# A change to a kernel

A Trainium2 kernel in Tile. Each change is traced through the code before it is run; then its result is given, and at the end why.

## The inputs

From the reference program:

~~~python
D_MODEL = 1024
BATCH = 1
SEQ = 128
DEPTH = 2
DEC_BATCH = 1
DEC_SEQ = 512
PAST_LEN = 128
GRID_W = 64
MLA_HEADS = 6
MLA_NOPE = 64
MLA_ROPE = 32
MLA_DV = 64
MLA_KV_RANK = 128
DIFF_HEADS = 6
DIFF_DH = 32
DIFF_DV = 2 * DIFF_DH
FOURIER_GROUPS = 4
FOURIER_GROUP_W = 64
FOURIER_WIDTH = FOURIER_GROUPS * FOURIER_GROUP_W
MIX_WIDTH = MLA_HEADS * MLA_DV + DIFF_HEADS * DIFF_DV + FOURIER_WIDTH
D_FF = 2816
CONV_W = 3
ROPE_BASE = 10000.0
Q_BLOCK = 128
EPS = 1e-6
MLA_SCALE = (MLA_NOPE + MLA_ROPE) ** -0.5
DIFF_SCALE = DIFF_DH ** -0.5
_MLA_Q_END = MLA_HEADS * (MLA_NOPE + MLA_ROPE)
_CKV_END = _MLA_Q_END + MLA_KV_RANK
_KROPE_END = _CKV_END + MLA_ROPE
_DQ_END = _KROPE_END + DIFF_HEADS * 2 * DIFF_DH
_DK_END = _DQ_END + DIFF_HEADS * 2 * DIFF_DH
_DV_END = _DK_END + DIFF_HEADS * DIFF_DV
IN_COLS = _DV_END + FOURIER_WIDTH
IN_SPLITS = (_MLA_Q_END, _CKV_END, _KROPE_END, _DQ_END, _DK_END, _DV_END)
kernel_name = "hybrid_mla_diffattn_fnet_prefix_dit_step"
~~~

The reference program's inputs, by name, type and shape:

~~~text
x_prompt: float32 [1, 128, 1024]
x_sample: float32 [1, 512, 1024]
c: float32 [1, 1024]
cache_mla_ckv: float32 [1, 2, 128, 128]
cache_mla_krope: float32 [1, 2, 128, 32]
cache_diff_k: float32 [1, 2, 128, 6, 64]
cache_diff_v: float32 [1, 2, 128, 6, 64]
c_ctx: float32 [1024]
w_ada: float32 [2, 1024, 6144]
b_ada: float32 [2, 6144]
g_mix_norm: float32 [2, 1024]
g_ffn_norm: float32 [2, 1024]
w_in: float32 [2, 1024, 2144]
g_kv_norm: float32 [2, 128]
w_uk: float32 [2, 128, 384]
w_uv: float32 [2, 128, 384]
lam_q1: float32 [2, 32]
lam_k1: float32 [2, 32]
lam_q2: float32 [2, 32]
lam_k2: float32 [2, 32]
g_diff_subln: float32 [2, 64]
w_out: float32 [2, 1024, 1024]
w_up: float32 [2, 1024, 5632]
w_conv: float32 [2, 3, 5632]
w_down: float32 [2, 2816, 1024]
g_final: float32 [1024]
~~~

## The kernel

This version passes the check below. Parts that the changes do not touch are left out, as marked.

~~~python
import itertools
import math
from contextlib import ExitStack, contextmanager
import numpy as np
import concourse.bass as bass
import concourse.tile as tile
from concourse import mybir
from concourse.masks import make_identity
from concourse._compat import with_exitstack
F32 = mybir.dt.float32
F32R = mybir.dt.float32r
BF16 = mybir.dt.bfloat16
AF = mybir.ActivationFunctionType
ALU = mybir.AluOpType
AX = mybir.AxisListType
DRAM = bass.MemoryType.DRAM
PSUM = bass.MemoryType.PSUM
P = 128
L = 2
D = 1024
NC_TOK = 128
NL_TOK = 512
# ... lines 23 to 35 stand in the diff
@with_exitstack
def backbone_kernel(ctx: ExitStack, tc: tile.TileContext, A, O):
    nc = tc.nc
    gp = ctx.enter_context(tc.tile_pool(name="gp", bufs=1))
    dp = ctx.enter_context(tc.tile_pool(name="dp", bufs=1, space=DRAM))
    gps = ctx.enter_context(tc.tile_pool(name="gps", bufs=1, space=PSUM))
    def tpt(nm):
        return gps.tile([P, 512], F32, name=nm, tag="tp", bufs=2)
    def const(name, shape):
        t = gp.tile(shape, F32, name="c_" + name)
        nc.sync.dma_start(out=t, in_=A[name])
        return t
    scT = const("condT", [P, NK, 2])
    nc.scalar.activation(out=scT, in_=scT, func=AF.Silu)
    bada = const("b_ada", [P, L, 48])
    gmix = const("g_mix", [P, L, NK])
    ident = gp.tile([P, P], F32, name="ident")
    make_identity(nc, ident)
    ones = gp.tile([P, 1], F32, name="ones")
    nc.vector.memset(ones, 1.0)
    onesr = gp.tile([1, P], F32, name="onesr")
    nc.vector.memset(onesr, 1.0)
    nhalf = gp.tile([P, 16], F32, name="nhalf")
    nc.vector.memset(nhalf, -0.5)
    mods = gp.tile([P, L, 48, 2], F32, name="mods")
    gain = gp.tile([P, L, 2, NK, 2], F32, name="gain")
    C = {}
    def late_consts(tmp):
        lam = tmp("lamv")[:, :L * 128].rearrange("p (l a d) -> p l a d", l=L, a=4)
        nc.sync.dma_start(out=lam, in_=A["lam"])
        for nm, sh in (("cos", [P, NL_TOK]), ("sin", [P, NL_TOK]), ("perm", [P, P]),
                       ("sel", [P, 2]), ("scv", [P, 1]), ("g_sub", [P, L]), ("g_kv", [P, L]),
                       ("g_ffn", [P, L, NK]), ("g_fin", [P, NK])):
            C[nm] = const(nm, sh)
        lamt = tmp("lamt")[:, :L * 64].rearrange("p (l a d) -> p l a d", l=L, a=2)
        nc.vector.tensor_tensor(out=lamt, in0=lam[:, :, 0::2, :], in1=lam[:, :, 1::2, :], op=ALU.mult)
        lams = gp.tile([P, L, 2], F32, name="lams")
        nc.vector.tensor_reduce(out=lams, in_=lamt, axis=AX.X, op=ALU.add)
        nc.scalar.activation(out=lams, in_=lams, func=AF.Exp)
        neglam = gp.tile([P, L], F32, name="neglam")
        nc.vector.tensor_tensor(out=neglam, in0=lams[:, :, 1], in1=lams[:, :, 0], op=ALU.subtract)
        gs = gp.tile([P, L], F32, name="gs")
        for l in range(L):
            li = 0.8 - 0.6 * math.exp(-0.3 * l)
            nc.vector.tensor_scalar(out=neglam[:, l:l + 1], in0=neglam[:, l:l + 1], scalar1=-li, scalar2=None,
                                    op0=ALU.add)
            nc.vector.tensor_scalar(out=gs[:, l:l + 1], in0=C["g_sub"][:, l:l + 1], scalar1=1.0 - li, scalar2=None,
                                    op0=ALU.mult)
        C["neglam"], C["gs"] = neglam, gs
    @contextmanager
    def later(n):
        p = tc.cur_priority
        tc.cur_priority = p + n
        yield
        tc.cur_priority -= n
    def hi_lo(hi, lo, src, lo_eng=None):
        nc.scalar.copy(out=hi, in_=src)
# ... lines 93 to 100 stand in the diff
        hi_lo(hi[:, :n], lo[:, :n], raw[:, :n], lo_eng)
        return hi, lo
    def on(c):
        return nc.gpsimd if c == "P" else nc.vector
    def mm3(out, lh, ll, rh, rl, first, last):
        nc.tensor.matmul(out, lhsT=lh, rhs=rh, start=first, stop=False)
# ... lines 107 to 114 stand in the diff
        nc.scalar.activation(out=t, in_=t, func=AF.Silu)
        return t
    def ada_dve(l, j, wt, scond, junk):
        nc.sync.dma_start(out=wt, in_=A["w_adaT"][l, j])
        for c in range(2):
            nc.vector.tensor_tensor_reduce(
                out=junk, in0=wt, in1=scond[:, c], op0=ALU.mult, op1=ALU.add,
                scale=1.0, scalar=0.0, accum_out=mods[:, l, j, c:c + 1])
        nc.vector.tensor_scalar(out=mods[:, l, j], in0=mods[:, l, j], scalar1=bada[:, l, j:j + 1], scalar2=None,
                                op0=ALU.add)
    def ada_pool(l, j, wt, scond, prod):
        nc.sync.dma_start(out=wt, in_=A["w_adaT"][l, j])
        for c in range(2):
            nc.gpsimd.tensor_tensor(out=prod[:, c], in0=wt, in1=scond[:, c], op=ALU.mult)
            nc.scalar.activation(out=prod[:, c], in_=prod[:, c], func=AF.Copy, accum_out=mods[:, l, j, c:c + 1])
        nc.vector.tensor_scalar(out=mods[:, l, j], in0=mods[:, l, j], scalar1=bada[:, l, j:j + 1], scalar2=None,
                                op0=ALU.add)
    def ada_pe(j, wt, t):
        nc.sync.dma_start(out=wt, in_=A["w_ada0"][j])
        for k in range(NK):
            nc.tensor.matmul(t, lhsT=wt[:, 128 * k:128 * k + 128], rhs=scT[:, k], start=k == 0, stop=k == NK - 1)
        nc.vector.tensor_scalar(out=mods[:, 0, j], in0=t, scalar1=bada[:, 0, j:j + 1], scalar2=None, op0=ALU.add)
    def make_gain(l, n, k0=0, k1=NK):
        g = gmix if n == 0 else C["g_ffn"]
        for c in range(2):
            nc.vector.scalar_tensor_tensor(
                out=gain[:, l, n, k0:k1, c], in0=mods[:, l, 24 * n + 8 + k0:24 * n + 8 + k1, c], scalar=1.0,
                in1=g[:, l, k0:k1], op0=ALU.add, op1=ALU.mult)
    SEG = ((0, 128, 0), (LO, 512, 1))
    def rstd_bcast(sq, rhs, n, width, pool, eps=None, lat=None):
        pc, pl = tpt("rsc"), (lat or tpt)("rsl")
        for i in range(5):
            c0 = 0 if i == 0 else LO + 128 * (i - 1)
            nc.tensor.matmul(pc[:, 256 + n * i:256 + n * i + n], lhsT=sq[:, c0:c0 + 128], rhs=rhs, start=True, stop=True)
        ms = pool.tile([P, 10], F32, name="ms", tag="ms")
        if eps is None:
            nc.vector.tensor_scalar(out=ms[:, :5 * n], in0=pc[:, 256:256 + 5 * n], scalar1=1.0 / width, scalar2=EPS,
                                    op0=ALU.mult, op1=ALU.add)
        else:
            nc.vector.scalar_tensor_tensor(out=ms[:, :5 * n], in0=pc[:, 256:256 + 5 * n], scalar=1.0 / width, in1=eps,
                                           op0=ALU.mult, op1=ALU.add)
        rs = pool.tile([P, 10], F32, name="rs", tag="rs")
        nc.gpsimd.tensor_tensor(out=rs[:, :5 * n], in0=ms[:, :5 * n], in1=nhalf[:, :5 * n], op=ALU.pow)
        rb = pool.tile([P, 642], F32, name="rb", tag="t640")
        for i0, i1 in ((0, 1), (1, 5)):
            nc.vector.tensor_copy(
                rb[:, 128 * i0:128 * i1].rearrange("p (a b) -> p a b", b=128 // n),
                rs[:, n * i0:n * i1].unsqueeze(2).to_broadcast([P, n * (i1 - i0), 128 // n]))
            for i in range(i0, i1):
                o = pc[:, 0:128] if i == 0 else pl[:, 128 * (i - 1):128 * i]
                nc.tensor.matmul(o, lhsT=rb[:, 128 * i:128 * i + 128], rhs=ident, start=True, stop=True)
        return pc[:, 0:128], pl
    def sumsq(acc, xm, m, pool, o, w, eng=None):
# ... lines 168 to 170 left out
        sq = pool.tile([P, 642], F32, name="sq", tag="t640")
        nc.scalar.activation(out=sq[:, o:o + w], in_=xm[:, o:o + w], func=AF.Square)
        if m < NK - 1:
            (eng or nc.gpsimd).tensor_tensor(out=acc[:, o:o + w], in0=acc[:, o:o + w], in1=sq[:, o:o + w], op=ALU.add)
        return sq
    def stats(hf, bd, sqs, pool):
        pc = tpt("rsh")
        toks = ((0, LO, bd - 128), (bd, bd + 128, TW - 128))[hf]
        for i, c0 in enumerate(toks):
            for n, q in enumerate(sqs):
# ... lines 181 to 183 left out
        nc.vector.tensor_scalar(out=ms[:, :3], in0=pc[:, 400:403], scalar1=1.0 / D, scalar2=EPS,
                                op0=ALU.mult, op1=ALU.add)
        rs = pool.tile([P, 10], F32, name="rs", tag="rs")
        nc.gpsimd.tensor_tensor(out=rs[:, :3], in0=ms[:, :3], in1=nhalf[:, :3], op=ALU.pow)
        rb = pool.tile([P, 642], F32, name="rb", tag="t640")
        nc.vector.tensor_copy(rb[:, :384].rearrange("p (a b) -> p a b", b=128),
                              rs[:, :3].unsqueeze(2).to_broadcast([P, 3, 128]))
        for i, n in enumerate((128, 128, bd - LO - 128 if hf == 0 else TW - bd - 256)):
            nc.tensor.matmul(pc[:, 128 * i:128 * i + n], lhsT=rb[:, 128 * i:128 * i + 128], rhs=ident[:, 128 - n:128],
                             start=True, stop=True)
        if hf == 0:
            return (0, 128, 0, pc[:, 0:128]), (LO, bd - LO, 1, pc[:, 128:128 + bd - LO])
        return ((bd, TW - bd, 1, pc[:, 0:TW - bd]),)
    def modulate(l, n, k, x, rb, hh, hl, pool, lo_pool=False):
        first = rb[0][0] == 0
        for t in (hh, hl):
            for z in ((0, 130) if first else (644,)):
                nc.gpsimd.memset(t[:, z:z + 2].bitcast(F32), 0.0)
        tt = pool.tile([P, 642], F32, name="nt", tag="t640")
        for o, w, c, r in rb:
            t = tt[:, o:o + w]
            nc.vector.scalar_tensor_tensor(out=t, in0=x[:, o:o + w], scalar=gain[:, l, n, k, c:c + 1],
                                           in1=r, op0=ALU.mult, op1=ALU.mult)
            sh = mods[:, l, 24 * n + k, c:c + 1]
            hi, lo = hh[:, o + 2:o + 2 + w], hl[:, o + 2:o + 2 + w]
            if lo_pool:
                nc.scalar.activation(out=t, in_=t, func=AF.Identity, bias=sh, scale=1.0)
                hi_lo(hi, lo, t, nc.gpsimd)
                continue
# ... lines 213 to 218 stand in the diff
            dk = [dp.tile([3, P, KW], F32, name=f"dk{p}_{l}") for p in range(NPAIR)]
            dq = [dp.tile([3, P, QW], F32, name=f"dq{p}_{l}") for p in range(NPAIR)]
            mq = dp.tile([6, P, 2, TW], F32, name=f"mq_{l}")
            mk = dp.tile([6, P, 2, KW], F32, name=f"mk_{l}")
            def t640(nm):
                return ap.tile([P, 642], F32, name=nm, tag="t640", bufs=T640_BUFS)
            def rtt(nm):
                return ap.tile([P, 642], F32, name=nm, tag="rt", bufs=RT_BUFS)
            def att(nm):
                return ap.tile([P, 642], F32, name=nm, tag="at", bufs=2)
            def avt(nm):
                return pp.tile([P, 512], F32, name=nm, tag="av", bufs=1)
            class Sm:
                def __init__(self, big):
                    self.big = big
                def tile(self, s, d, name, tag):
                    return self.big(name) if tag == "t640" else ap.tile(s, d, name=name, tag=tag, bufs=2)
            sm, sma = Sm(rtt), Sm(att)
            hh, hl = h_tiles(l, "n")
            def one(nm):
                return ap.tile([P, 2], F32, name=nm, tag=nm, bufs=8)
            def mmt(nm):
                return pp.tile([P, 512], F32, name=nm, tag="mm", bufs=1)
            def sct(nm):
                return pp.tile([P, 1024], F32, name=nm, tag="sc", bufs=2)
# ... lines 244 to 246 left out
            def proj(j, wide=False, mid=None, dst=None, scale=None):
                hi, lo = weight(A["w_in"][l, j], 1024, on(W_ENG[j]))
# ... lines 249 to 251 left out
                for i, (c0, w) in enumerate(PH):
                    t = pt[:, 512 * i:512 * i + 512] if wide else mmt("proj")
                    with later(0 if wide else FILL):
                        for k in range(NK):
                            r = slice(c0, c0 + w)
                            s = slice(128 * k, 128 * k + 128)
                            mm3(t[:, :w], hi[:, s], lo[:, s], hh[k][:, r], hl[k][:, r], k == 0, k == NK - 1)
                    ps.append(t[:, :w])
                    if dst is not None:
                        evac(dst, ps, scale, i)
                    if mid and i == 0:
                        next(mid, None)
                return ps
            def evac(dst, ps, scale=None, only=None):
                for i, ((o, w), s) in enumerate(zip(PH, ps)):
                    if only is not None and i != only:
                        continue
                    if scale is None:
                        nc.scalar.copy(out=dst[:, o - 2:o - 2 + w], in_=s)
                    else:
                        nc.scalar.activation(out=dst[:, o - 2:o - 2 + w], in_=s, func=AF.Copy, scale=scale)
            def rotate(x32, lat0, j, pe=False):
                raw = x32[:, lat0:lat0 + 512]
                a = rtt("ra")[:, :512]
                if pe:
                    sw = mmt("swap")
                    nc.tensor.matmul(sw, lhsT=C["perm"], rhs=raw, start=True, stop=True)
                    nc.vector.tensor_tensor(out=a, in0=sw, in1=C["sin"], op=ALU.mult)
                else:
                    nc.sync.dma_start(out=a[0:64], in_=raw[64:128])
                    nc.sync.dma_start(out=a[64:128], in_=raw[0:64])
                    on(R_ENG[j]).tensor_tensor(out=a, in0=a, in1=C["sin"], op=ALU.mult)
                b = rtt("rb2")[:, :512]
                on("V" if R_ENG[j] == "W" else "P").tensor_tensor(out=b, in0=raw, in1=C["cos"], op=ALU.mult)
                nc.gpsimd.tensor_tensor(out=x32[:, 0:512], in0=a, in1=b, op=ALU.add)
            def x32t():
                return ap.tile([P, BW], F32, name="x32", tag="x32", bufs=2)
            def diff_k(p, wide=False, ps=None, mid=None):
# ... lines 290 to 295 left out
                nc.sync.dma_start(out=x[:, 512:640], in_=A["cache_dk"][l, p])
                rotate(x, 640 + LO, 2 * p, p < PE_ROT)
                b = base()
                hi_lo(b[:, 0, :KW], b[:, 1, :KW], x[:, :KW], on(B_ENG[2 * p]))
                nc.sync.dma_start(out=dk[p][0:2].rearrange("s d n -> d s n"), in_=b[:, :, :KW].bitcast(F32))
                nc.sync.dma_start(out=dk[p][2], in_=b[:, 0, :KW].bitcast(F32))
            def diff_q(p, wide=False, ps=None, mid=None):
# ... lines 303 to 309 left out
                hi_lo(b[:, 0, :QW], b[:, 1, :QW], x[:, :QW], on(B_ENG[2 * p + 1]))
# ... lines 311 to 348 left out
            def v_split(vv, kt, src, eng=None):
                for i, t in enumerate(vv):
                    s = src[:, 128 * i:128 * i + 128].rearrange("p (e d) -> p e d", e=2)
                    hi, lo = t[:, kt, 0::3, :], t[:, kt, 1:3, :]
                    nc.scalar.copy(out=hi, in_=s)
                    (eng or nc.vector).tensor_tensor(out=lo, in0=s, in1=hi.bitcast(F32), op=ALU.subtract)
            def norm_first(before):
                get = lambda: [weight(A["w_in"][l, j], 1024) for j in range(2)]
                ws = get() if l else None
                ps = [sct("pk"), sct("pq")]
                for n in range(2 * NK):
                    hf, k = (n // NK, n % NK) if l else (n % 2, n // 2)
                    c0, w = PH[hf]
                    if l == 0 and hf == 0:
                        before(k)
                        ws = ws or get()
# ... lines 365 to 371 left out
            def diff_v():
                vv = [vvt(f"VVd{p}") for p in range(NPAIR)]
                s0, s1, s2 = sct("vps0"), sct("vps1"), avt("vps2")
                ps = [s0[:, 0:384], s0[:, 512:896], s1[:, 0:384], s1[:, 512:896], s2[:, :384]]
                for i in range(4):
                    hi, lo = weight(A["w_v"][l, i], 768)
# ... lines 378 to 393 left out
            def soft(s_in, p_out, s_out):
                nm = one("nm")[:, 0:1]
# ... lines 396 to 417 left out
            def attend(nmap, scores, vv, p, e, of, sums=None):
# ... lines 419 to 434 left out
                for half in range(2):
                    a = [block(2 * half), block(2 * half + 1)]
                    ac = block(4) if half == 1 else None
                    for b0 in (0, 2, 4):
# ... lines 439 to 447 left out
                        th = ap.tile([P, 512], F32R, name="th", tag="th", bufs=PT_BUFS)
                        tl = ap.tile([P, 512], F32R, name="tl", tag="tl", bufs=PT_BUFS)
# ... lines 450 to 489 left out
                of = ap.tile([P, TW], F32, name="of", tag="of", bufs=OF_BUFS)
# ... lines 491 to 496 left out
            def diff_end(p, of, sums):
                sq = att("dsq")
# ... lines 499 to 501 left out
                rb = rstd_bcast(sq, C["sel"], 2, 64, sma, eps, avt)
# ... lines 503 to 505 left out
            def mla_ckv(wide=False):
# ... lines 507 to 511 left out
                sq = rtt("ckvsq")
                nc.scalar.activation(out=sq, in_=x, func=AF.Square)
                rb = rstd_bcast(sq, ones, 1, P, sm)
# ... lines 515 to 521 left out
            def mla_kv(p):
                ckv = xp[1]
                wh, wl = weight(A["w_ukv"][l, p], 256, on(W_ENG[14 + p]))
# ... lines 525 to 541 left out
                for k0, n in ((0, 4), (4, 2)):
# ... lines 543 to 548 left out
                    src = t.rearrange("p (k e d) -> p k e d", e=2, d=64)
                    hi, lo = vv[p][:, k0:k0 + n, 0::3, :], vv[p][:, k0:k0 + n, 1:3, :]
# ... lines 551 to 587 left out
            def fourier(u, oh, ol):
                ta = ap.tile([P, 2, 512], F32R, name="ta", tag="x32", bufs=2)
                nc.gpsimd.dma_start(out=ta, in_=A["dft_a"])
                tb = ap.tile([P, 2, 1282], F32R, name="tb", tag="base", bufs=2)
# ... lines 592 to 598 left out
                def left(g, c):
# ... lines 600 to 614 left out
                rh = ap.tile([1, 256], F32R, name="rowh")
                rl = ap.tile([1, 256], F32R, name="rowl")
# ... lines 617 to 649 left out
            if l == 0:
# ... lines 651 to 660 left out
                junk = ap.tile([P, 2 * 642], BF16, name="junk0", tag="t640", bufs=T640_BUFS)[:, :D]
# ... lines 662 to 664 left out
                def before(k):
                    for j, eng in zip((k, 8 + k), ADA_ENG[k]):
                        tag, n, b = next(slots)
# ... lines 668 to 670 left out
                        elif eng == "V":
# ... lines 672 to 677 left out
            xp = [tc.tile_pool(name=f"ax{l}", bufs=1, side="right", reuse_waits="tile")]
            xg = xp[0]
            xp[0] = xg.__enter__()
# ... lines 681 to 686 left out
            def gate(n):
                for _ in range(min(n, len(gates))):
                    w, t = raw_tile(), mmt("ada2p")[:, :2]
                    with later(FILL):
                        ada_pe(gates.pop(0), w, t)
            z = x32t()
            nc.gpsimd.memset(z, 0.0)
            for s in range(2):
                for r, c in ((slice(64, 96), slice(512, KW)), (slice(96, 128), slice(0, 512))):
# ... lines 696 to 699 left out
            vv, of, c, g, ws = [], {}, {}, None, []
            job = {"q": diff_q, "k": diff_k, "n": mla_qnope}
            for t in SEQ[l].split():
# ... lines 703 to 708 left out
                elif a == "m":
# ... lines 710 to 712 left out
                elif a in job:
                    job[a](p, mid=m)
                elif a in "AB":
                    mla_rope(a, m)
                elif a == "K":
                    g = mla_kv(p)
                elif a == ".":
                    next(g)
                elif a == "g":
                    gate(1)
                elif a == "e":
                    diff_end(p, *c[p])
                elif a == "U":
                    u = fourier_u(m)
                elif a == "P":
                    oh, ol = h_tiles(l, "o")
                    for p in range(NPAIR):
                        put(3 + p, c[p][0], oh, ol)
                elif a == "p":
                    put(p, of[p], oh, ol)
                elif a == "F":
                    fourier(u, oh, ol)
                elif a == "w":
                    ws.append(weight(A["w_out"][l, p], 1024, on(WO_ENG[l][p])))
            xg.__exit__(None, None, None)
            return oh, ol, ws
    xspill = dp.tile([NK, P, TW], F32, name="xspill")
    def residual(x, ps, o, w, gate):
        nc.vector.scalar_tensor_tensor(out=x[:, o:o + w], in0=ps, scalar=gate, in1=x[:, o:o + w],
                                       op0=ALU.mult, op1=ALU.add)
    def x_pool(nm):
        g = tc.tile_pool(name=nm, bufs=1, side="right", reuse_waits="tile")
        p = g.__enter__()
        xs = [p.tile([P, TW], F32, name=f"x{m}_{nm}") for m in range(NK)]
        acc = lambda: p.tile([P, TW], F32, name="acc_" + nm, tag="acc")
        return xs, acc, lambda: g.__exit__(None, None, None)
    def first():
        xs, accs, close = x_pool("xin")
        class Pl:
            n = 0
            def tile(self, s, d, name, tag):
# ... lines 754 to 760 stand in the diff
            nc.sync.dma_start(out=xs[m], in_=A["xT"][m])
            sq = sumsq(acc, xs[m], m, pl, 0, TW, nc.vector)
        rb = [stats(hf, 321, [acc, sq], pl) for hf in range(2)]
# ... lines 764 to 781 stand in the diff
                scond = ada_cond(fp.tile([P, 2, D], F32, name="scond", tag="scond"))
                junk = fp.tile([P, D], BF16, name="junk", tag="junk")
                if "P" in engs:
                    prod = xpool.tile([P, 2, D], F32, name="prod", tag="prod")
                def step(n):
                    for _ in range(min(n, len(js))):
                        ll, j = js.pop(0)
                        wt = (xpool if xpool and j % 2 else fp).tile([P, D], F32, name="ada", tag="ada", bufs=ADA_BUFS)
                        if engs[j - 24:j - 23] == "P":
                            ada_pool(ll, j, wt, scond, prod)
                        else:
                            ada_dve(ll, j, wt, scond, junk)
                return step
            def load_x(m0, m1):
                for m in range(m0, m1):
# ... lines 797 to 802 stand in the diff
                if l == 0:
                    step = ada_list([(l, j) for j in range(24, 40)], wop, ADA2_ENG)
                step(ADA2_STEP[0])
                for hf, (c0, w) in enumerate(((0, 322), (322, 320))):
# ... lines 807 to 813 stand in the diff
                        for k in (3, 4, 5, 6, 7, 0, 1, 2):
                            s = slice(128 * k, 128 * k + 128)
                            mm3(t, ws[m][0][:, s], ws[m][1][:, s], oh[k][:, r], ol[k][:, r], k == 3, k == 2)
                        gt = mods[:, l, 16 + m]
                        if hf == 0:
                            residual(xs[m], t[:, 0:128], 0, 128, gt[:, 0:1])
                            residual(xs[m], t[:, LO:322], LO, 192, gt[:, 1:2])
                        else:
                            residual(xs[m], t, 322, 320, gt[:, 1:2])
                        sq = sumsq(acc, xs[m], m, pool, c0, w)
                        if hf == 0:
                            step(ADA2_STEP[m + 1])
                    rb.append(stats(hf, 322, [acc, sq], pool))
# ... lines 827 to 868 stand in the diff
                        make_gain(l + 1, 0)
                last = f0 + nf == NFF
                for hs in ((0,), (1,)) if last else ((0, 1),):
                    for m in range(NK):
                        wh, wl = weight3(A["w_down"][l, m, :, 128 * f0:128 * (f0 + nf)], 128 * nf)
                        gt = mods[:, l, 40 + m]
                        for hf in hs:
                            t = pst("dn")[:, :322]
                            for j in range(nf):
                                s = slice(128 * j, 128 * j + 128)
                                mm3(t, wh[:, s], wl[:, s], G[j][0][:, hf], G[j][1][:, hf], j == 0, j == nf - 1)
                            if hf == 0:
                                residual(xs[m], t[:, 1:129], 0, 128, gt[:, 0:1])
                                residual(xs[m], t[:, 131:322], LO, 191, gt[:, 1:2])
                            else:
                                residual(xs[m], t[:, 0:321], 321, 321, gt[:, 1:2])
                            if last:
                                sq = sumsq(acc, xs[m], m, pool, 321 * hf, 321)
                        if l + 1 < L and hs == (1,):
                            nc.sync.dma_start(out=xspill[m], in_=xs[m])
                    if last:
# ... lines 890 to 896 stand in the diff
                                                                   op0=ALU.mult, op1=ALU.mult)
                                    dst = O["yc"][k] if c == 0 else O["yl"][k][:, o - LO:o - LO + w]
                                    nc.sync.dma_start(out=dst, in_=y[:, o:o + w])
            if l + 1 < L:
                return xs, rb, close
        close()
    x = first()
    for l in range(L):
        x = ffn(l, *attention(l, *x))
MOD_ENG = ('VVPPVPVVPVVVVPVV', 'VVVVVVVVVVVVVVVV')
MOD2_ENG = ('PPPPPPPPPPVVPVPV', 'VPVVVVVVVVPVVVPV')
WO_ENG = ("VVVVVVVV", "VVVVVVVV")
FILL = 5000
ADA_BUFS = 2
ADA2_ENG = "VPVPVPVPVPVPVPVP"
RAWX = 1
XL = 2
ADA2_STEP = (0, 0, 0, 2, 2, 3, 3, 3, 3)
COMB = (1,)
W_ENG = 'VVPPPPPPVPPPPPPVP'
B_ENG = 'PPPPPPPPPPPPVPVPV'
R_ENG = 'PVPPPPPPP'
O_ENG = 'PPPPPVVP'
N_ENG = 'PPPPP'
SEQ = ('q1 d00 d01 k2 q2 K0 B+ . g d10 A+ e0 . d11 g g n0 e1 g d20 K1 n1+ d21 . g n2+ g g . K2 U+ . g g m00 . e2 m01 P m10 F p0 m11 p1 m20 w0 w1 m21 p2', 'd00 q1 d01 k2 q2 K0 d10 g B+ . g g A+ e0 . K1 g d11 e1 n0 g n1+ d20 . n2+ . g K2 g . d21 U+ m00 . g g e2 P m01 m10 F m11 p0 m20 w0 w1 m21 p2 p1')
PE_ROT = 1
ADA_ENG = ('VG', 'GP', 'GV', 'GP', 'VV', 'PP', 'GV', 'PG')
T640_BUFS = 6
RT_BUFS = 2
FB = {"sq": 2, "nt": 3, "rb": 2, "y": 3}
# ... lines 927 to 932 stand in the diff
    hi = b.astype(np.uint32).view(np.float32)
    return hi, (x - hi).astype(np.float32)
def _tables():
    f = np.float32
    inv = (f(10000.0) ** (-np.arange(8, dtype=f) / f(8))).astype(f)
    t = np.arange(NL_TOK)
    ang = {0: (t // 64).astype(f)[None, :] * inv[:, None], 1: (t % 64).astype(f)[None, :] * inv[:, None]}
    blk = np.repeat(np.concatenate([ang[0], ang[1]] * 2, 0), 4, 0)
    cos, sin = np.cos(blk).astype(f), np.sin(blk).astype(f)
    sin[:64] *= -1.0
    perm = np.zeros((P, P), f)
    for d in range(P):
        perm[(d + 64) % P, d] = 1.0
    sel = np.zeros((P, 2), f)
    sel[:64, 0] = 1.0
    sel[64:, 1] = 1.0
    scv = np.ones((P, 1), f)
# ... lines 950 to 962 left out
    for i in range(2):
        r = slice(128 * i, 128 * i + 128)
# ... lines 965 to 973 left out
def _layout(i):
# ... lines 975 to 979 left out
    o["xT"] = x.reshape(NK, P, TW)
    cond = np.stack([a["c_ctx"], a["c"][0]])
    o["cond"] = cond
    o["condT"] = cond.reshape(2, NK, P).transpose(2, 1, 0)
    wa = a["w_ada"]
    o["w_adaT"] = wa.transpose(0, 2, 1).reshape(L, 48, P, D)
    o["w_ada0"] = wa[0].reshape(NK, P, 48, P).transpose(2, 1, 0, 3)[:24].reshape(24, P, D)
    o["b_ada"] = a["b_ada"].reshape(L, 48, P).transpose(2, 0, 1)
    col = lambda v: v.reshape(L, NK, P).transpose(2, 0, 1)
    o["g_mix"], o["g_ffn"] = col(a["g_mix_norm"]), col(a["g_ffn_norm"])
    o["g_fin"] = a["g_final"].reshape(NK, P).T
    o["g_sub"] = np.tile(a["g_diff_subln"], (1, 2)).T
    o["g_kv"] = a["g_kv_norm"].T
    o["w_conv"] = a["w_conv"].reshape(L, 3, 2, NFF, P).transpose(4, 0, 3, 2, 1)
# ... lines 994 to 1000 left out
    tiles = []
# ... lines 1002 to 1006 left out
    o["w_in"] = t.reshape(L, 14, NK, P, P).transpose(0, 1, 3, 2, 4).reshape(L, 14, P, D)
# ... lines 1008 to 1010 left out
    o["w_out"] = mt(a["w_out"], NK)
    o["w_up"] = mt(a["w_up"], 2 * NFF).reshape(L, 2, NFF, P, D).transpose(0, 2, 1, 3, 4)
    o["w_down"] = mt(a["w_down"], NK)
# ... lines 1014 to 1018 left out
_OUT = {"yc": (NK, P, 128), "yl": (NK, P, 512), "ckv": (L, P, 128), "kr": (L, 32, 128),
# ... lines 1020 to 1040 left out
~~~

## The check

Each version is built for the chip and then run in the instruction-level simulator with its race detector on. The run must end, and the outputs must be finite and agree with the reference within bounds. A version can fail by a data race, a semaphore race, a deadlock, NaN or inf, wrong values, a read of memory that it has not written, or a refusal by the build. The simulator fills memory that was never written with NaN and refuses most reads of bytes that still belong to an earlier tile. Tile gives a tile its slot at its first write; tiles of one tag take their slots in the order in which the code first writes them, while other ready work may be reordered; a deadlock over slots is found when the kernel is built.

## Change 1, to the kernel above

~~~diff
--- before.py
+++ after.py
@@ -23,13 +23,15 @@
 TW = 642
 LO = 130
 HW = 646
+HT = 648
 NK = 8
 NPAIR = 3
 NFF = 22
 EPS = 1e-6
 MLA_SCALE = 96 ** -0.5
 DIFF_SCALE = 32 ** -0.5
-FGROUPS = ((0, 8), (8, 8), (16, 6))
+FGROUPS = (((0, 8), (8, 8), (16, 6)), ((0, 4), (4, 4), (8, 4), (12, 4), (16, 4), (20, 2)))
+SEVEN = (1,)
 KW = 768
 QW = 512 + TW
 BW = 512 + 128 + TW
@@ -93,8 +95,8 @@
         (lo_eng or nc.vector).tensor_tensor(out=lo, in0=src, in1=hi.bitcast(F32), op=ALU.subtract)
     def raw_tile(pool=None, bufs=2):
         return (pool or gp).tile([P, 1024], F32, name="raw", tag="raw", bufs=bufs)
-    def weight(src, n, lo_eng=None, pool=None, bufs=2, rpool=None):
-        raw = raw_tile(rpool, 2 if rpool is None else 1)
+    def weight(src, n, lo_eng=None, pool=None, bufs=2, rpool=None, rbufs=1):
+        raw = raw_tile(rpool, 2 if rpool is None else rbufs)
         nc.sync.dma_start(out=raw[:, :n], in_=src)
         hi = (pool or gp).tile([P, 1024], F32R, name="whi", tag="whi", bufs=bufs)
         lo = (pool or gp).tile([P, 1024], F32R, name="wlo", tag="wlo", bufs=bufs)
@@ -107,8 +109,8 @@
         nc.tensor.matmul(out, lhsT=lh, rhs=rl, start=False, stop=False)
         nc.tensor.matmul(out, lhsT=ll, rhs=rh, start=False, stop=last)
     def h_tiles(l, tag):
-        hh = [gp.tile([P, HW], F32R, name=f"hh{k}_{tag}{l}", tag=f"hh{k}") for k in range(NK)]
-        hl = [gp.tile([P, HW], F32R, name=f"hl{k}_{tag}{l}", tag=f"hl{k}") for k in range(NK)]
+        hh = [gp.tile([P, HT], F32R, name=f"hh{k}_{tag}{l}", tag=f"hh{k}") for k in range(NK)]
+        hl = [gp.tile([P, HT], F32R, name=f"hl{k}_{tag}{l}", tag=f"hl{k}") for k in range(NK)]
         return hh, hl
     def ada_cond(t):
         nc.sync.dma_start(out=t, in_=A["cond"].unsqueeze(0).to_broadcast([P, 2, D]))
@@ -213,6 +215,17 @@
             nc.scalar.activation(out=hi, in_=t, func=AF.Identity, bias=sh, scale=1.0)
             nc.vector.scalar_tensor_tensor(out=lo, in0=t, scalar=sh, in1=hi.bitcast(F32),
                                            op0=ALU.add, op1=ALU.subtract)
+    def modulate32(l, n, k, x, rb, h32, pool):
+        first = rb[0][0] == 0
+        for z in ((0, 130) if first else (644,)):
+            nc.gpsimd.memset(h32[:, z:z + 2], 0.0)
+        tt = pool.tile([P, HT], F32, name="nt", tag="t640")
+        for o, w, c, r in rb:
+            t = tt[:, o:o + w]
+            nc.vector.scalar_tensor_tensor(out=t, in0=x[:, o:o + w], scalar=gain[:, l, n, k, c:c + 1],
+                                           in1=r, op0=ALU.mult, op1=ALU.mult)
+            nc.scalar.activation(out=h32[:, o + 2:o + 2 + w], in_=t, func=AF.Identity,
+                                 bias=mods[:, l, 24 * n + k, c:c + 1], scale=1.0)
     def attention(l, xs, rb, close_x):
         with tc.tile_pool(name=f"at{l}", bufs=1, side="left", reuse_waits="tile") as ap, \
                 tc.tile_pool(name=f"ap{l}", bufs=1, space=PSUM, reuse_waits="tile") as pp:
@@ -754,7 +767,7 @@
                 if tag != "t640":
                     return gp.tile(s, d, name=name, tag=tag, bufs=2)
                 self.n += 1
-                return gp.tile([P, HW], d, name=f"{name}{self.n}", tag=f"hl{7 - self.n % 6}")
+                return gp.tile([P, HT], d, name=f"{name}{self.n}", tag=f"hl{7 - self.n % 6}")
         pl = Pl()
         acc = accs()
         for m in range(NK):
@@ -764,18 +777,24 @@
         return xs, rb, close
     def ffn(l, oh, ol, ws):
         xs, accs, close = x_pool(f"x{l}")
+        seven = l in SEVEN
+        fb = FB7 if seven else FB
         with tc.tile_pool(name=f"ff{l}", bufs=1, side="left", reuse_waits="tile") as fp, \
                 tc.tile_pool(name=f"fps{l}", bufs=1, space=PSUM, reuse_waits="tile") as pf, ExitStack() as fpx:
             class Pl:
                 def tile(self, s, d, name, tag):
-                    return fp.tile(s, d, name=name, tag=name, bufs=FB.get(name, 2))
+                    t = TAG7.get(name, name) if seven else name
+                    return fp.tile([P, HT] if s == [P, 642] else s, d, name=name, tag=t, bufs=fb.get(t, 2))
             pool = Pl()
             turn = itertools.count()
             def weight3(src, n):
                 p = fp if next(turn) % 3 == 2 else None
-                return weight(src, n, None, p, 1 if p else 2, p)
+                return weight(src, n, None, p, 1 if p else 2, p, 2 if seven else 1)
             wconv = fp.tile([P, NFF, 2, 3], F32, name="wconv")
             nc.sync.dma_start(out=wconv, in_=A["w_conv"][:, l])
+            if seven:
+                nc.vector.tensor_scalar(out=wconv[:, :, 1, :], in0=wconv[:, :, 1, :], scalar1=-1.0, scalar2=None,
+                                        op0=ALU.mult)
             def pst(nm):
                 return pf.tile([P, 512], F32, name=nm, tag="f", bufs=6)
             def ada_list(js, xpool=None, engs=""):
@@ -797,6 +816,10 @@
                     nc.sync.dma_start(out=xs[m], in_=A["xT"][m] if l == 0 else xspill[m])
             load_x(0, XL)
             acc = accs()
+            if seven:
+                hx = tc.tile_pool(name=f"h32{l}", bufs=1, side="right", reuse_waits="tile")
+                hp = hx.__enter__()
+                h32 = [hp.tile([P, HW], F32, name=f"h32_{k}") for k in range(NK)]
             with tc.tile_pool(name=f"wo{l}", bufs=1, side="left", reuse_waits="tile") as wop:
                 ws, rb = list(ws), []
                 step = lambda n: None
@@ -807,7 +830,8 @@
                     for m in range(NK):
                         if hf == 0:
                             if m > 1:
-                                ws.append(weight(A["w_out"][l, m], 1024, on(WO_ENG[l][m]), wop, NK - 2, fp if m % 3 == RAWX else None))
+                                ws.append(weight(A["w_out"][l, m], 1024, on(WO_ENG[l][m]), wop, NK - 2, fp if m % 3 == RAWX else None,
+                                                 2 if seven else 1))
                             load_x(max(m, XL), m + 1)
                         t = pst("wo")[:, :w]
                         r = slice(2 + c0, 2 + c0 + w)
@@ -827,42 +851,158 @@
                     step(16)
                     if hf == 0:
                         make_gain(l, 1)
-                    for k in range(NK):
-                        modulate(l, 1, k, xs[k], rb[hf], oh[k], ol[k], pool, MOD2_ENG[l][8 * hf + k] == "P")
+                    if not seven:
+                        for k in range(NK):
+                            modulate(l, 1, k, xs[k], rb[hf], oh[k], ol[k], pool, MOD2_ENG[l][8 * hf + k] == "P")
+                    elif hf == 0:
+                        for k in range(NK):
+                            modulate32(l, 1, k, xs[k], rb[0], h32[k], pool)
+                            hi_lo(oh[k][:, :324], ol[k][:, :324], h32[k][:, :324], on(MOD7[k]))
                 hh, hl = oh, ol
+            if seven:
+                tp_ = fpx.enter_context(tc.tile_pool(name=f"ft{l}", bufs=1, side="left", reuse_waits="tile"))
+                th = [tp_.tile([P, 3, 324], F32R, name=f"th{k}") for k in range(4)]
+                tl = [tp_.tile([P, 3, 324], F32R, name=f"tl{k}") for k in range(4)]
+                for k in range(4):
+                    for i in (k, k + 4):
+                        modulate32(l, 1, i, xs[i], rb[1], h32[i], pool)
+                    b11, b12 = h32[k][:, 0:324], h32[k][:, 322:646]
+                    b21, b22 = h32[k + 4][:, 0:324], h32[k + 4][:, 322:646]
+                    ta = pool.tile([P, HT], F32, name="ta", tag="t640")
+                    tb = pool.tile([P, HT], F32, name="tb", tag="t640")
+                    nc.vector.tensor_tensor(out=ta[:, 324:], in0=b22, in1=b12, op=ALU.subtract)
+                    nc.vector.scalar_tensor_tensor(out=tb[:, :324], in0=ta[:, 324:], scalar=-1.0, in1=b11,
+                                                   op0=ALU.mult, op1=ALU.subtract)
+                    hi_lo(th[k][:, 1], tl[k][:, 1], tb[:, :324])
+                    nc.gpsimd.tensor_tensor(out=ta[:, :324], in0=b11, in1=b12, op=ALU.subtract)
+                    hi_lo(hh[k][:, 324:], hl[k][:, 324:], ta[:, :324], nc.gpsimd)
+                    nc.vector.scalar_tensor_tensor(out=tb[:, 324:], in0=tb[:, :324], scalar=-1.0, in1=b21,
+                                                   op0=ALU.mult, op1=ALU.subtract)
+                    hi_lo(th[k][:, 0], tl[k][:, 0], ta[:, 324:])
+                    hi_lo(hh[k + 4][:, 324:646], hl[k + 4][:, 324:646], h32[k + 4][:, 324:], nc.gpsimd)
+                    hi_lo(th[k][:, 2], tl[k][:, 2], tb[:, 324:])
+                hx.__exit__(None, None, None)
             gpl = fpx.enter_context(tc.tile_pool(name=f"fg{l}", bufs=1, side="left", reuse_waits="tile"))
             step = lambda n: None
             if l + 1 < L:
                 step = ada_list([(l, j) for j in range(40, 48)] + [(l + 1, j) for j in range(48)])
             acc = accs()
-            for f0, nf in FGROUPS:
+            def taps(d, t, cw):
+                nc.scalar.activation(out=d, in_=t[:, 1:323], func=AF.Copy, scale=cw[:, 1:2])
+                nc.vector.scalar_tensor_tensor(out=d, in0=t[:, 0:322], scalar=cw[:, 0:1], in1=d,
+                                               op0=ALU.mult, op1=ALU.add)
+                nc.vector.scalar_tensor_tensor(out=d, in0=t[:, 2:324], scalar=cw[:, 2:3], in1=d,
+                                               op0=ALU.mult, op1=ALU.add)
+            def ctile(gv):
+                return gpl.tile([P, 2, 322], F32, name="cg" if gv == 0 else "cv", tag=f"c{gv}", bufs=2)
+            def glu(c):
+                nc.scalar.activation(out=c[0], in_=c[0], func=AF.Silu)
+                nc.gpsimd.tensor_tensor(out=c[0], in0=c[0], in1=c[1], op=ALU.mult)
+                n = GV7 if seven else GV_BUFS
+                gh = gpl.tile([P, 2, 322], F32R, name="gh", tag="gh", bufs=n)
+                gl = gpl.tile([P, 2, 322], F32R, name="gl", tag="gl", bufs=n)
+                hi_lo(gh, gl, c[0], nc.gpsimd)
+                return gh, gl
+            def up(j):
+                c = []
+                for gv in range(2):
+                    wh, wl = weight3(A["w_up"][l, j, gv], 1024)
+                    ct = ctile(gv)
+                    for hf in range(2):
+                        t = pst("up")[:, :324]
+                        r = slice(322 * hf, 322 * hf + 324)
+                        for k in range(NK):
+                            s = slice(128 * k, 128 * k + 128)
+                            mm3(t, wh[:, s], wl[:, s], hh[k][:, r], hl[k][:, r], k == 0, k == NK - 1)
+                        taps(ct[:, hf], t, wconv[:, j, gv])
+                    c.append(ct)
+                return glu(c)
+            def rhs(n, k):
+                t, r = {1: (0, slice(0, 324)), 2: (4, slice(0, 324)), 3: (4, slice(322, 646)),
+                        5: (0, slice(324, 648))}.get(n, (None, {7: 0, 6: 1, 4: 2}.get(n)))
+                if t is None:
+                    return th[k][:, r], tl[k][:, r]
+                return hh[t + k][:, r], hl[t + k][:, r]
+            def seven_up(order):
+                st, half = {}, None
+                for j, n in order:
+                    if j not in st:
+                        d = st[j] = {}
+                        p = fp if next(turn) % 2 else None
+                        g, v = [raw_tile(p, 2) for _ in range(2)]
+                        for gv, t in enumerate((g, v)):
+                            nc.sync.dma_start(out=t, in_=A["w_up"][l, j, gv])
+                        x = gpl.tile([P, 1024], F32, name="x12", tag="x12", bufs=2)
+                        wa, wb, wc, wd = g[:, :512], g[:, 512:], v[:, :512], v[:, 512:]
+                        d["w"] = {1: wa, 2: wb, 3: wb, 4: wd, 5: x[:, :512], 6: x[:, 512:], 7: wc}
+                        nc.gpsimd.tensor_tensor(out=x[:, :512], in0=wc, in1=wd, op=ALU.add)
+                        nc.gpsimd.tensor_tensor(out=x[:, 512:], in0=x[:, :512], in1=wa, op=ALU.add)
+                        nc.gpsimd.tensor_tensor(out=wc, in0=wc, in1=wa, op=ALU.add)
+                        d["s"] = pool.tile([P, HT], F32, name="s1u2", tag="t640")
+                        d["c"] = [ctile(0), ctile(1)]
+                    d = st[j]
+                    if n == 3:
+                        nc.gpsimd.tensor_tensor(out=d["w"][2], in0=d["w"][2], in1=d["w"][6], op=ALU.add)
+                    if half is None:
+                        p = fp if next(turn3) % 3 == 2 else None
+                        half = [(p or gp).tile([P, 1024], F32R, name=nm, tag=nm, bufs=1 if p else 2) for nm in ("whi", "wlo")]
+                        o = 0
+                    else:
+                        o = 512
+                    wh, wl = (t[:, o:o + 512] for t in half)
+                    if o:
+                        half = None
+                    hi_lo(wh, wl, d["w"][n])
+                    bank = {1: "A", 2: "A", 6: "B", 7: "B", 4: "B", 5: "C", 3: "C"}[n]
+                    if n in (1, 6, 5):
+                        d[bank] = pst("up")[:, :324]
+                    t = d[bank]
+                    for k in range(4):
+                        s = slice(128 * k, 128 * k + 128)
+                        mm3(t, wh[:, s], wl[:, s], *rhs(n, k), n in (1, 6, 5) and k == 0, k == 3)
+                    s1, u2 = d["s"][:, :324], d["s"][:, 324:]
+                    cw = wconv[:, j]
+                    if n == 1:
+                        nc.scalar.copy(out=s1, in_=t)
+                    elif n == 6:
+                        nc.vector.tensor_tensor(out=u2, in0=t, in1=s1, op=ALU.add)
+                    elif n == 2:
+                        taps(d["c"][0][:, 0], t, cw[:, 0])
+                    elif n == 7:
+                        u = pool.tile([P, HT], F32, name="u3c", tag="t640")
+                        nc.vector.tensor_tensor(out=u[:, :324], in0=t, in1=s1, op=ALU.add)
+                        nc.vector.tensor_tensor(out=u[:, 324:], in0=d["C"], in1=u[:, :324], op=ALU.add)
+                        taps(d["c"][1][:, 1], u[:, 324:], cw[:, 1])
+                    elif n == 4:
+                        d["v"] = pool.tile([P, HT], F32, name="cc", tag="t640")
+                        nc.vector.tensor_tensor(out=d["v"][:, :324], in0=t, in1=s1, op=ALU.add)
+                        taps(d["c"][1][:, 0], d["v"][:, :324], cw[:, 1])
+                    elif n == 3:
+                        nc.vector.tensor_tensor(out=d["v"][:, 324:], in0=t, in1=u2, op=ALU.add)
+                        taps(d["c"][0][:, 1], d["v"][:, 324:], cw[:, 0])
+                        st[j]["g"] = glu(d["c"])
+                    yield j, n, st[j].get("g") if n == 3 else None
+            turn3, gs_ = itertools.count(), {}
+            if seven:
+                order = [(0, 1), (1, 1), (0, 2), (1, 2), (0, 6), (0, 5), (0, 7), (1, 6), (0, 4), (0, 3), (1, 5), (1, 7)]
+                for j in range(2, NFF):
+                    order += [(j, 1), (j, 6), (j - 1, 4), (j - 1, 3), (j, 5), (j, 2), (j, 7)]
+                order += [(NFF - 1, 4), (NFF - 1, 3)]
+                made = seven_up(order)
+                after = {j: (j + 1, 7) if j + 1 < NFF else (j, 3) for j in range(NFF)}
+            for f0, nf in FGROUPS[l]:
                 G = []
-                for j in range(f0, f0 + nf):
-                    c = []
-                    for gv in range(2):
-                        wh, wl = weight3(A["w_up"][l, j, gv], 1024)
-                        ct = gpl.tile([P, 2, 322], F32, name="cg" if gv == 0 else "cv", tag=f"c{gv}", bufs=2)
-                        cw = wconv[:, j, gv]
-                        for hf in range(2):
-                            t = pst("up")[:, :324]
-                            r = slice(322 * hf, 322 * hf + 324)
-                            for k in range(NK):
-                                s = slice(128 * k, 128 * k + 128)
-                                mm3(t, wh[:, s], wl[:, s], hh[k][:, r], hl[k][:, r], k == 0, k == NK - 1)
-                            d = ct[:, hf]
-                            nc.scalar.activation(out=d, in_=t[:, 1:323], func=AF.Copy, scale=cw[:, 1:2])
-                            nc.vector.scalar_tensor_tensor(out=d, in0=t[:, 0:322], scalar=cw[:, 0:1], in1=d,
-                                                           op0=ALU.mult, op1=ALU.add)
-                            nc.vector.scalar_tensor_tensor(out=d, in0=t[:, 2:324], scalar=cw[:, 2:3], in1=d,
-                                                           op0=ALU.mult, op1=ALU.add)
-                        c.append(ct)
-                    nc.scalar.activation(out=c[0], in_=c[0], func=AF.Silu)
-                    nc.gpsimd.tensor_tensor(out=c[0], in0=c[0], in1=c[1], op=ALU.mult)
-                    gh = gpl.tile([P, 2, 322], F32R, name="gh", tag="gh", bufs=GV_BUFS)
-                    gl = gpl.tile([P, 2, 322], F32R, name="gl", tag="gl", bufs=GV_BUFS)
-                    hi_lo(gh, gl, c[0], nc.gpsimd)
-                    G.append((gh, gl))
-                    step(3)
+                if seven:
+                    for j, n, g in made:
+                        if g:
+                            gs_[j] = g
+                        if (j, n) == after[f0 + nf - 1]:
+                            break
+                    G = [gs_.pop(j) for j in range(f0, f0 + nf)]
+                else:
+                    for j in range(f0, f0 + nf):
+                        G.append(up(j))
+                        step(3)
                 if f0 + nf == NFF:
                     step(48)
                     if l + 1 < L:
@@ -890,7 +1030,7 @@
                         rb[hs[0]] = stats(hs[0], 321, [acc, sq], pool)
                         if l + 1 == L:
                             for k in range(NK):
-                                y = pool.tile([P, 642], F32, name="y", tag="t640")
+                                y = pool.tile([P, HT], F32, name="y", tag="t640")
                                 for o, w, c, r in rb[hs[0]]:
                                     nc.vector.scalar_tensor_tensor(out=y[:, o:o + w], in0=xs[k][:, o:o + w],
                                                                    scalar=C["g_fin"][:, k:k + 1], in1=r,
@@ -927,6 +1067,10 @@
 PT_BUFS = 3
 OF_BUFS = 4
 GV_BUFS = 10
+GV7 = 5
+MOD7 = "VPVPVPVP"
+FB7 = {"nt": 4, "rb": 2, "sq": 2}
+TAG7 = {"ta": "nt", "tb": "sq", "s1u2": "nt", "u3c": "rb", "cc": "sq", "y": "nt"}
 def _split12(x):
     b = np.ascontiguousarray(x, np.float32).view(np.uint32).astype(np.uint64)
     b = (b + 0x7FF + ((b >> 12) & 1)) & 0xFFFFF000
~~~

### Trace

1. The hunks in order.
- Constants: `HT = 648`, per-layer `FGROUPS`, `SEVEN = (1,)`.
- `weight` gains `rbufs` for tag "raw" in a passed pool.
- `h_tiles` and `Pl` in `first` widen `hh*`/`hl*` tiles to 648 columns.
- `modulate32` writes fp32 tiles `h32[k]` of shape [P, 646].
- `ffn`: tags are remapped by `TAG7`/`FB7`, the value taps are negated, and pool `h32{l}` opens on the right side.
- The `wo` loop passes `rbufs`; for layer 1, half 0 uses `modulate32` and `hi_lo` into columns 0:324.
- A new block builds `th`/`tl` and reuses `hh[k][:, 324:]`.
- `seven_up` forms seven products in three PSUM tiles of tag "f" (6 bufs) per j.
- `y` is widened, and `GV7 = 5` is added.

2. Layer 0 runs `up(j)`, which is the removed loop with unchanged slices. The removed block held no explicit waits, since Tile generates them. All "raw" tiles in `fp` get 2 bufs when `seven`.

3. Are the operands written? `h32` columns 0:2 and 130:132 are memset, and 2:130 and 132:324 come from half 0. Half 1 has `bd = 322`, width 320, so it writes 324:644, and the memset covers 644:646. `hh[k][:, 324:648]` is written for k<4 and `hh[k+4][:, 324:646]` for the others. `rhs(3)` reads 322:646, whose first two columns come from `hi_lo(oh[k][:, :324], ...)`. `ta`, `tb`, `s1`, `u2`, `u` and `d["v"]` halves are each written before they are read.

4. The algebra, with A = [wa wb; wc wd].
- Right sides: R1 = b11, R2 = b21, R3 = b22, R5 = b11−b12, R7 = b22−b12, R6 = b12−b22−b11, R4 = −R6−b21.
- Left sides: x5 = wc+wd, x6 = wa+wc+wd, w7 = wc+wa, w3 = wb+x6.
- Gate half 0 is P1+P2 = wa·b11 + wb·b21.
- Gate half 1 is bank C (P5+P3) plus `u2` (P6+P1). The x6·b22 terms cancel to leave wb·b22. The b11 coefficient is wc+wd−x6+wa = 0, and the b12 coefficient is wa.
- Value half 1 is P6+P7+P1+P5: b11 gives 0, b12 gives −wc, b22 gives −wd.
- Value half 0 is P6+P7+P4+P1: b11 gives −wc, b12 gives 0, b22 gives 0, b21 gives −wd.
- The line `scalar1=-1.0` on `wconv[:, :, 1, :]` restores both signs.
- The update of `d["w"][2]` at n == 3 follows (j,2), and `wc` is updated after `x[:, :512]` has read it.

5. PSUM. `start` is set only at n in (1, 6, 5), each on a fresh tile, and later products go without it. The Trainium skill, page "PSUM — Partial Sum Buffer", states that `last_mm` leaves the bits set and that hardware allows a synchronised read of a partial sum. At n == 7, `u[:, :324]` reads only `t`, and the next line reads `d["C"]` with an SBUF second input, so no instruction has two PSUM inputs. GpSimd touches only SBUF tiles. The "f" order is A0, A1, B0, C0, B1, C1, A2, B2. A2 takes the slot of A0, released at (0,2); B2 takes that of A1, released at (1,2). At a group end, after (j+1,7), only B and C of j+1 stay live, leaving four slots for "dn".

6. Do the "raw" slots suffice? `turn` is still 0, so j=0 uses `gp` and j=1 uses `fp`, each with two tiles in two slots. For j=2 the tiles go to `gp` again. Those of j=0 were last read at (0,4) and (0,3), which the order places before (2,1). In the steady state j−2 finished at (j−2,3), before (j,1).

At the first group end `turn` stands at 5, eight `weight3` calls bring it to 13, and these calls run after (4,7). Tile j=4 (count 4, even) holds both `gp` raw slots: `g` is still needed at (4,3) and `v` at (4,4). Those two steps are traced only in the next group.

7. Follow the down weights of group (0,4). Counts 5 to 12 give `% 3 == 2` for 5, 8 and 11, which use `fp`. Counts 6, 7, 9, 10 and 12 use `p = None`, so `raw_tile(None, 2)` asks `gp` for tag "raw". At m=1 (count 6) the tile needs a `gp` slot, which frees only after (4,4) reads `wd` or (4,3) reads `wb`.

8. Can (4,4) run ahead of the waiting m=1 tile? Other ready work may be reordered, so the question is which tags (4,4) needs.
- Products are numbered from 0, and each even-numbered one opens a new `half`.
- The prologue has 12 products, and j=2, 3, 4 add 7 each, so (4,7) is number 32. It opens `half` number 16 at offset 0; 16 % 3 = 1, so this is a `gp` whi/wlo tile with its upper half unwritten.
- (5,1) is number 33 and fills that upper half. (5,6) is number 34 and opens half 17, with 17 % 3 = 2, in `fp`. (4,4) is number 35 and uses the upper half of that `fp` tile.
- The `fp` tags "whi"/"wlo" have one buffer. Half 17 is first written after the down weights of counts 5, 8 and 11 in code order.
- Those three take `fp` raw slots, last held by j=3, which finished at (3,3). Their matmuls need "dn" tiles of tag "f".

9. Tag "f" is first written in code order: dn(m=0), dn(m=1), and onward. dn(m=3), count 8, comes after dn(m=1), whose first write is a matmul that needs the m=1 weights. The `fp` whi tile of m=3 is released only after the dn(m=3) matmuls. The `fp` tile of m=6 follows it, and half 17 follows that.

The cycle runs as follows. The m=1 raw tile waits on (4,4) or (4,3). (4,4) waits on half 17, which waits on the release of the m=6 and m=3 tiles. Those wait on dn(m=3), which waits on dn(m=1), which waits on the m=1 raw tile.

The other exit is (4,3), number 36. It opens half 18 in `gp`, whose first write follows the `gp` whi tile of m=1 in tag order, and that tile needs the m=1 raw tile. Both raw slots of j=4 therefore stay held.

10. Does `gp` "raw" have more than two slots? Every printed request gives 2: `raw_tile(pool=None, bufs=2)`, `2 if rpool is None`, and `raw_tile(p, 2)`. The count of `turn` is also fixed: in layer 1 only `seven_up` and the down loop advance it, and j=0..4 take counts 0..4.

11. Remaining places. `GV7 = 5` covers groups of 4, since G of j=4 appears only after the down loop. Tag "nt" holds `s1u2` of two j values, well inside 4 bufs. Before padding, SBUF grows by 20672 bytes for `h32` and 31104 bytes for `th`/`tl` per partition, against five fewer G buffers. The total cannot be formed, because the attention allocations are left out. The order of pool exits is properly nested on both sides.

12. Weighing. The values and written ranges close on printed lines. The slot cycle of steps 7 to 9 holds on every schedule, because it follows from tag order and two-slot counts, and it arises at build. A space refusal is possible but not shown by the printed lines. The forecast is a deadlock over the `gp` "raw" slots at the first down group of layer 1.

Verdict before the run: it deadlocks (chance of passing: 6 in 100).

### Result

The version deadlocked.

~~~text
DeadlockException: Deadlock detected!
Tile raw_15056 (needed by I-15057, InstDMACopy from kernel.py::100) is waiting for a slot of tag 'raw' (without tag= or offset=, a tile's tag is its name) of pool 'gp' (bufs=2); all of that tag's slots are held by raw_14874, raw_14875.
Tile whi_15233 (needed by I-15235, InstTensorCopy from kernel.py::94) is waiting for a slot of tag 'whi' (without tag= or offset=, a tile's tag is its name) of pool 'ff1' (bufs=1); all of that tag's slots are held by whi_15128.
Tile raw_15302 (needed by I-15304, InstDMACopy from kernel.py::934) is waiting for a slot of tag 'raw' (without tag= or offset=, a tile's tag is its name) of pool 'ff1' (bufs=2); all of that tag's slots are held by raw_15231, raw_15301.
If the tiles on a line above must be live at the same time, raise bufs= for their tag or give some of them another tag.
  line 1181, in kernel: with tile.TileContext(nc, schedule_with_timeline_sim=True) as tc:
~~~

## Why change 1 failed

Another version passed the same check. Against the failing version (the hunks that bear on the fault; 3 others are left out):

~~~diff
--- before.py
+++ after.py
@@ -923,13 +923,32 @@
                 if t is None:
                     return th[k][:, r], tl[k][:, r]
                 return hh[t + k][:, r], hl[t + k][:, r]
+            open_, turn3, gs_ = [], itertools.count(), {}
+            def half_weight(src):
+                n = src.shape[1]
+                if not open_:
+                    p = fp if next(turn3) % 3 == 2 else None
+                    t = [(p or gp).tile([P, 1024], F32R, name=nm, tag=nm, bufs=1 if p else 2) for nm in ("whi", "wlo")]
+                    open_.append(t)
+                    o = 0
+                else:
+                    t, o = open_.pop(), 512
+                hi, lo = (x[:, o:o + n] for x in t)
+                hi_lo(hi, lo, src)
+                return hi, lo
+            def down_weight(m, f0, nf):
+                if m % 2 == 0:
+                    raw = raw_tile((None, fp)[(f0 + nf + 1) % 2], 2).rearrange("p (m c) -> p m c", m=2)
+                    nc.sync.dma_start(out=raw[:, :, :128 * nf],
+                                      in_=A["w_down"][l, m:m + 2, :, 128 * f0:128 * (f0 + nf)].rearrange("m p c -> p m c"))
+                    gs_["raw"] = raw
+                return half_weight(gs_["raw"][:, m % 2, :128 * nf])
             def seven_up(order):
-                st, half = {}, None
+                st = {}
                 for j, n in order:
                     if j not in st:
                         d = st[j] = {}
-                        p = fp if next(turn) % 2 else None
-                        g, v = [raw_tile(p, 2) for _ in range(2)]
+                        g, v = [raw_tile((None, fp)[j % 2], 2) for _ in range(2)]
                         for gv, t in enumerate((g, v)):
                             nc.sync.dma_start(out=t, in_=A["w_up"][l, j, gv])
                         x = gpl.tile([P, 1024], F32, name="x12", tag="x12", bufs=2)
@@ -1010,7 +1019,10 @@
                 last = f0 + nf == NFF
                 for hs in ((0,), (1,)) if last else ((0, 1),):
                     for m in range(NK):
-                        wh, wl = weight3(A["w_down"][l, m, :, 128 * f0:128 * (f0 + nf)], 128 * nf)
+                        if seven:
+                            wh, wl = down_weight(m, f0, nf)
+                        else:
+                            wh, wl = weight3(A["w_down"][l, m, :, 128 * f0:128 * (f0 + nf)], 128 * nf)
                         gt = mods[:, l, 40 + m]
                         for hf in hs:
                             t = pst("dn")[:, :322]
~~~

The code and the message give tag "raw" of `gp` two slots, and the check states that a tag's tiles are first written in code order.

In `seven_up`, `p = fp if next(turn) % 2 else None` puts `g` and `v` of j=4 (count 4) in both `gp` slots. The first group breaks after (4,7), while (4,4) and (4,3) still need `wd` and `wb`. The down loop's `weight3` takes counts 5 to 12, and m=1 (count 6) asks `gp` for a third "raw" tile. This is likely raw_15056, behind raw_14874 and raw_14875.

Neither reader can run ahead. (4,4) needs the single `fp` "whi" slot after m=6 (likely whi_15233). That tile waits on m=3 (likely whi_15128), whose "dn" tile follows that of m=1. (4,3) needs a `gp` "whi" tile ordered after m=1's. raw_15302, likely `v` of j=5, is stuck behind m=6.

In the earlier passing kernel, every `weight3` raw tile was last read by its own `hi_lo`, so none outlived a group.

The repair cures the cycle. `raw_tile((None, fp)[j % 2], 2)` keeps the even in-flight j in `gp`, and `down_weight` uses `(f0 + nf + 1) % 2`, always 1, so `fp`.

The cycle lies in the program's own slot waits.

On a chip. The build stops while the instructions are being ordered, so no program exists and nothing reaches a chip.

The trace in hindsight. Steps 7 to 9 decided it, with the right cause. The counts hold on recount: `turn` is 5 at the break, counts 5, 8 and 11 go to `fp`, and (4,7), (4,4) and (4,3) are products 32, 35 and 36. The byte figures 20672 and 31104 also hold, before padding.

Step 5 is false in "`u[:, :324]` reads only `t`": the line also reads `s1` in SBUF, and `t` is its one PSUM input.

The trace named no second fault and did not foresee the message's third line, the `w_up` load blocked in `ff1`. Step 11 left the space total open because of left-out allocations.

To carry over. When a change keeps tiles of a tag live across a loop or group boundary, list which slots they hold at that boundary. Then check whether the code traced in between asks the same pool and tag for another slot before their last readers can run.
